# A change to a kernel

A Trainium2 kernel in raw Bass. Each change is traced through the code before it is run; then its result is given, and at the end why.

## The inputs

From the reference program:

~~~python
D_MODEL = 1024
BATCH = 1
SEQ = 512
DEPTH = 1
DEC_BATCH = 8
DEC_SEQ = 4
PAST_LEN = 4096
PAGE_SIZE = 128
SC_DIM = D_MODEL
SC_CONV_W = 3
SSD_EXPAND = 2
SSD_INNER = SSD_EXPAND * D_MODEL
SSD_HEADDIM = 64
SSD_HEADS = SSD_INNER // SSD_HEADDIM
SSD_GROUPS = 4
SSD_STATE = 128
SSD_CONV_W = 4
SSD_CONV_DIM = SSD_INNER + 2 * SSD_GROUPS * SSD_STATE
SSD_CHUNK = 128
MEM_LEN = 256
MEM_HEADS = 4
MEM_HEAD_DIM = D_MODEL // MEM_HEADS
MEM_DIM = MEM_HEADS * MEM_HEAD_DIM
N_BRANCHES = 3
IN_SIZES = (SC_DIM, SC_DIM, SC_DIM, SSD_INNER, SSD_CONV_DIM, SSD_HEADS, MEM_DIM, N_BRANCHES * D_MODEL)
IN_PROJ_DIM = 3 * SC_DIM + SSD_INNER + SSD_CONV_DIM + SSD_HEADS + MEM_DIM + N_BRANCHES * D_MODEL
N_EXP_GROUPS = 4
EXP_PER_GROUP = 8
N_EXPERTS = N_EXP_GROUPS * EXP_PER_GROUP
EXP_TOPK = 2
EXP_FF = 512
MOE_BLOCK = 128
ALPHA = (2 * DEPTH) ** 0.25
BETA = (8 * DEPTH) ** -0.25
LN_EPS = 1e-5
RMS_EPS = 1e-6
kernel_name = "hybrid_sconv_ssd_memxattn_hiermoe_deepnorm_step"
~~~

The reference program's inputs, by name, type and shape:

~~~text
x_prompt: float32 [1, 512, 1024]
x_sample: float32 [8, 4, 1024]
mem_prompt: float32 [1, 256, 1024]
cache_mem_k: float32 [1, 8, 256, 4, 256]
cache_mem_v: float32 [1, 8, 256, 4, 256]
state_sconv: float32 [1, 8, 2, 1024]
state_ssd_conv: float32 [1, 8, 3, 3072]
state_ssd: float32 [1, 8, 32, 64, 128]
w_in: float32 [1, 1024, 12320]
w_sconv: float32 [1, 3, 1024]
w_sconv_out: float32 [1, 1024, 1024]
w_ssd_conv: float32 [1, 4, 3072]
b_ssd_conv: float32 [1, 3072]
ssd_dt_bias: float32 [1, 32]
ssd_a_log: float32 [1, 32]
ssd_d: float32 [1, 32]
ssd_norm_w: float32 [1, 2048]
w_ssd_out: float32 [1, 2048, 1024]
w_mem_k: float32 [1, 1024, 1024]
w_mem_v: float32 [1, 1024, 1024]
w_mem_out: float32 [1, 1024, 1024]
w_o: float32 [1, 1024, 1024]
ln1_g: float32 [1, 1024]
ln1_b: float32 [1, 1024]
w_router_grp: float32 [1, 1024, 4]
b_router_grp: float32 [1, 4]
w_router_exp: float32 [1, 1024, 32]
b_router_exp: float32 [1, 32]
w_exp_in: float32 [1, 32, 1024, 1024]
w_exp_out: float32 [1, 32, 512, 1024]
ln2_g: float32 [1, 1024]
ln2_b: float32 [1, 1024]
~~~

## The kernel

This version passes the check below. Parts that the changes do not touch are left out, as marked.

~~~python
from contextlib import ExitStack, contextmanager
import concourse.bass as bass
from concourse import mybir
F32 = mybir.dt.float32
F32R = mybir.dt.float32r
I32 = mybir.dt.int32
U32 = mybir.dt.uint32
ALU = mybir.AluOpType
ACT = mybir.ActivationFunctionType
AX = mybir.AxisListType
ds = bass.ds
P = 128
# ... lines 13 to 20 left out
INNER, HEADS, HD, GROUPS, NS = 2048, 32, 64, 4, 128
# ... lines 22 to 24 left out
CT = XT + 2 * GROUPS
CHUNKS = SEQ // P
# ... lines 27 to 35 left out
N_X, N_S, N_Z, N_B, N_A, N_KV, N_M, N_O = 24, 32, 16, 24, 16, 16, 16, 8
DENSE = N_X + N_S + N_Z + N_B + N_A + N_KV + N_M + N_O
STEPS = GROUPS * CHUNKS
# ... lines 39 to 68 left out
def build(nc, A):
    with ExitStack() as ctx:
        at = [nc.sbuf_base + 31 & ~31]
        def place(name, shape, dt=F32, base=None):
# ... lines 73 to 76 left out
            where = at[0] if base is None else base
            if base is None:
# ... lines 79 to 105 left out
        xh = place("xh", [P, KT, T], F32R, r_x)
        xl = place("xl", [P, KT, T], F32R, r_x + KT * T * 4)
# ... lines 108 to 126 left out
        cvnew = place("cvnew", [P, CT, NSEQ + 1, 3], F32, t0 + 2304)
# ... lines 128 to 209 left out
        before = small_tile("before", [P, TT + 1, NE])
# ... lines 211 to 242 left out
        evac = sem("evac")
        tmp_free = sem("tmp_free")
        dve_c, pool_c = sem("dve_c"), sem("pool_c")
        x_hi, x_lo = sem("x_hi"), sem("x_lo")
        dt_mm, dt_v, dt_a, acs_st = sem("dt_mm"), sem("dt_v"), sem("dt_a"), sem("acs_st")
        pads, silu_done = sem("pads"), sem("silu_done")
# ... lines 249 to 252 left out
        stored = sem("stored")
        sm_in, sa, sb_, sst_in, sst_pe, sst_add, sst_out = (
            sem("sm_in"), sem("sa"), sem("sb_"), [sem(f"sst_in{i}") for i in range(3)], sem("sst_pe"),
            sem("sst_add"), [sem("sst_out0"), sem("sst_out1")])
        dt_v1, sst_y, sm_btok = sem("dt_v1"), sem("sst_y"), sem("sm_btok")
        s_free, s_bc, e_in, cm_ready = sem("s_free"), sem("s_bc"), sem("e_in"), sem("cm_ready")
        names = ("z_prod sq_done ss_done rms_mm rst yn_ready yh_done yl_done prod ah_done al_done spill a_vc_in mem_vc_in mem_hi mem_lo kv_a mkT_mm mkT_v "
                 "kv_st kvb_in0 kvb_in1 kvb_in2 sc_mm sm_neg sm_exp sm_p pt_mm pt_a o_mm o_hi o_lo s_own g_done kvb_used "
                 "mg_t mg_a mg_v xt_in ln_in o_bank o_tile xpre ln_sd ln_add x1_st tr_mm tr_a lg_mm r1_v r1_a r2_v rank_mm in_v "
                 "tab_mm slot_v gi_v xT_mm xg_hi xg_lo sil h_v hT_mm hT_hi hT_lo y_ev0 y_ev1 "
                 "g_in0 g_in1 sc_out0 sc_out1 cur cur_ov fin_in0 fin_in1 fin_in2 fin_in3 gate_v gd_a f_mm f_v f_a f_sd f_p f_st ov_p on").split()
        Z = {n_: sem("z_" + n_) for n_ in names}
        eraw_in = [sem(f"eraw_in{i}") for i in range(ERAW)]
        S0, U0, n, u = {}, {}, 0, 0
        for name, slabs, units in (("X", N_X, 24), ("S", N_S, 32), ("Z", N_Z, 16), ("B", N_B, 16), ("A", N_A, 16),
                                   ("KV", N_KV, 0), ("M", N_M, 16), ("O", N_O, 0)):
            S0[name], U0[name] = n, u
            n, u = n + slabs, u + units
        ident = cst[:, C_ID:C_ID + P]
        tri = cst[:, C_TRI:C_TRI + P]
        ones = cst[:, C_ONE:C_ONE + P]
        mean = cst[:, C_MEAN:C_MEAN + P]
        def ix(b, i=None, k=0):
            return b if i is None else i * k + b
        def fills(b, i=None, k=0):
            return 16 * (b // RING + 1) if i is None else i * (16 * k // RING) + 16 * (b // RING + 1)
        def prompt_sample(flat, pad):
            w = LS + pad
            return flat[:, pad:pad + SEQ], flat[:, pad + SEQ:pad + SEQ + NSEQ * w].rearrange("p (b l) -> p b l", l=w)[:, :, pad:]
        def by_seq(ap):
            return ap.rearrange("p (b l) -> p b l", l=LS)
        block = ctx.enter_context(nc.Block())
        @block.sync
        def _(sp_):
            def load(b, i=None, k=0):
                sp_.wait_ge(w_lo, ix(b + 1, i, k))
                src = A["slabs"][b] if i is None else A["slabs"][ds(ix(b, i, k), 1)].rearrange("o p n -> p (o n)")
                sp_.dma_start(raw[:, b % RING], src).then_inc(raw_in[b % RING], 16)
            def load_x(c):
                sp_.dma_start(xraw[:, 2 * c:2 * c + 2], A["xT"][:, 2 * c:2 * c + 2]).then_inc(x_in[c], 16)
            load_x(0)
            load(0)
            load_x(1)
            load_x(2)
            load_x(3)
            load(1)
            sp_.dma_start(wcv[:], A["wcv"]).then_inc(in_sem["conv"], 16)
            sp_.dma_start(cvprev[:], A["cvprev"]).then_inc(in_sem["conv"], 16)
            load(2)
            load(3)
            sp_.dma_start(wdt[:], A["wdt"]).then_inc(in_sem["dt"], 16)
            sp_.dma_start(dtb[:, 0], A["dt_bias"].partition_broadcast(P)).then_inc(in_sem["dt"], 16)
            sp_.dma_start(dtb[:, 1], A["a_log"].partition_broadcast(P)).then_inc(in_sem["dt"], 16)
            sp_.dma_start(cst[:], A["cst"]).then_inc(in_sem["cst"], 16)
            sp_.dma_start(wsc[:], A["wsc"]).then_inc(in_sem["conv"], 16)
            sp_.dma_start(sprev[:], A["sprev"]).then_inc(in_sem["conv"], 16)
            sp_.dma_start(normw[:], A["normw"]).then_inc(in_sem["norm"], 16)
            for half in range(2):
                sp_.dma_start(dskip[HD * half:HD * half + HD, :],
                              A["d_skip"][half].partition_broadcast(HD)
                              ).then_inc(in_sem["norm"], 16)
# ... lines 314 to 326 stand in the diff
                              ).then_inc(bc_in[it % 2], 16)
            def load_ef(it):
                g, c = divmod(it, CHUNKS)
                e = g * (CHUNKS - 1) + c - 1
                cols = A["acs"][HG * g:HG * g + HG, c * P:c * P + P].rearrange("(t two) l -> two t l", two=2)
                for half in range(2):
                    sp_.dma_start(Ef[HD * half:HD * half + HD, e % 2], cols[half].partition_broadcast(HD)).then_inc(ef_in[e % 2], 16)
            def spill(j):
                sp_.wait_ge(Z["al_done"], j + 1)
                sp_.dma_start(A["ahd"][j], tmp[:, HI_SLOT[j % 2], 0:T]).then_inc(Z["spill"], 16)
                sp_.dma_start(A["ald"][j], tmp[:, LO_SLOT[j % 2], 0:T]).then_inc(Z["spill"], 16)
            def store_h(g):
                sp_.wait_ge(grp_done, CHUNKS * (g + 1))
# ... lines 340 to 345 stand in the diff
                if it + 2 < STEPS:
                    sp_.wait_ge(mexp, it + 1)
                    load_bc(it + 2)
                if it % 4 == 0 and it:
                    spill(it // 2 - 1)
                    store_h(it // 4 - 1)
                load(b + RING)
                if it % 4 == 2:
                    spill(it // 2 - 1)
                if it + 2 < STEPS and (it + 2) % CHUNKS:
                    sp_.wait_ge(grp_done, it + 1)
                    load_ef(it + 2)
                load(b + RING + 1)
            sp_.wait_ge(grp_done, STEPS)
            cols = A["acs"][:, SEQ:T]
            sp_.dma_start(M_s[:], cols.partition_broadcast(SAMP)).then_inc(sm_in, 16)
            for half in range(2):
                sp_.dma_start(E_s[HD * half:HD * half + HD],
                              cols.rearrange("(t two) l -> two t l", two=2)[half].partition_broadcast(HD)
                              ).then_inc(e_in, 16)
            spill(KT - 1)
            store_h(GROUPS - 1)
            sp_.dma_start(A["snew"], snew[:]).then_inc(stored, 16)
            sp_.wait_ge(stored, 96)
            def load_h(b, half):
                if b >= 3:
                    sp_.wait_ge(sst_out[half], 16 * (b - 2))
                sp_.dma_start(hs[2 * (b % 3) + half][:], A["h0"][b][:, half * D:half * D + D]).then_inc(sst_in[b % 3], 16)
            def store_hs(b, half):
                sp_.wait_ge(sst_add, GROUPS * b + 2 * half + 2)
                sp_.dma_start(A["h_sample"][b][:, half * D:half * D + D], hs[2 * (b % 3) + half][:]).then_inc(sst_out[half], 16)
            for b in range(2):
                load_h(b, 0)
                load_h(b, 1)
            for z in range(N_Z):
                b = z - GROUPS - 1
                load(S0["Z"] + RING + z)
                if b == 0:
                    sp_.wait_ge(sb_, GROUPS)
                if 0 <= b < NSEQ - 2:
                    load_h(b + 2, 0)
                    load_h(b + 2, 1)
                if 0 <= b < NSEQ:
                    store_hs(b, 0)
                    store_hs(b, 1)
            def stream(first, count, k):
                with sp_.Fori(0, count // k) as i:
                    for m in range(k):
                        load(first + m, i, k)
            stream(S0["B"] + RING, N_B, 4)
            sp_.wait_ge(Z["spill"], 32 * KT)
            sp_.wait_ge(w_free, RING + S0["A"] - 1)
            sp_.dma_start(ah[:].bitcast(F32), A["ahd"].rearrange("k p t -> p k t")).then_inc(Z["a_vc_in"], 16)
            sp_.wait_ge(w_free, RING + S0["A"])
            sp_.dma_start(al[:].bitcast(F32), A["ald"].rearrange("k p t -> p k t")).then_inc(Z["a_vc_in"], 16)
            sp_.dma_start(memraw[:], A["memT"]).then_inc(Z["mem_vc_in"], 16)
            stream(S0["A"] + RING, N_A + N_KV, 4)
            sp_.wait_ge(Z["kv_a"], 1)
            sp_.dma_start(A["mk"].rearrange("(m p) d -> p m d", p=P), mk[:]).then_inc(stored, 16)
            sp_.wait_ge(Z["kv_a"], 3)
            sp_.dma_start(A["mv"].rearrange("(m p) d -> p m d", p=P), mv[:]).then_inc(Z["kv_st"], 16)
# ... lines 407 to 436 left out
            def eload(slot, src, wait=None):
                if wait is not None:
# ... lines 439 to 449 left out
            def eload_pair(e, base, i, k, parity):
                for m in range(ESLAB):
                    b = base + m
                    src = (w1, m, e) if m < KT else (w2, m - KT, e - 1)
                    src = src[0][src[2], src[1]] if i is None else src[0][ds(src[2], 1), src[1]].rearrange("o p n -> p (o n)")
# ... lines 455 to 495 left out
            sp_.wait_ge(stored, 112)
            sp_.wait_ge(Z["kv_st"], 16)
        @block.tensor
        def _(pe):
            pe.sem_inc(w_free, RING)
            def slab_unit(b, ub, sh, sl, i=None, k=0, ku=0, first=True, last=True, koff=0):
                pe.wait_ge(w_lo, ix(b + RING + 1, i, k))
                if first:
                    pe.wait_ge(evac, ix(ub + 1, i, ku))
                s = b % RING
                for kk in range(KT):
                    col = slice(kk * P, kk * P + P)
                    for m, (w, x) in enumerate(((wh, sh), (wh, sl), (wl, sh))):
                        for half in range(2):
                            r = nc.tensor.matmul(ps[:, 2 * (ub % 2) + half, 0:HT], w[:, s, col],
                                                 x[:, koff + kk, half * HT:half * HT + HT],
                                                 start=first and kk == 0 and m == 0,
                                                 stop=last and kk == KT - 1 and m == 2)
                r.then_inc(w_free, 1)
            def first_unit():
                pe.wait_ge(w_lo, RING + 1)
                for kk in range(KT):
                    if kk % 2 == 0:
                        pe.wait_ge(x_lo, kk // 2 + 1)
                    for m, (w, x) in enumerate(((wh, xh), (wh, xl), (wl, xh))):
                        for half in range(2):
                            r = nc.tensor.matmul(ps[:, half, 0:HT], w[:, 0, kk * P:kk * P + P], x[:, kk, half * HT:half * HT + HT],
                                                 start=kk == 0 and m == 0, stop=kk == KT - 1 and m == 2)
                r.then_inc(w_free, 1)
            first_unit()
            for m in range(1, 3):
                slab_unit(m, m, xh, xl)
            pe.wait_ge(in_sem["dt"], 48)
            for half in range(2):
                for kk in range(KT):
                    at_ = HEADS * (kk % 4)
                    r = nc.tensor.matmul(ps[at_:at_ + HEADS, 4 + half, 0:HT], wdt[:, kk], xraw[:, kk, half * HT:half * HT + HT],
                                         start=kk < 4, stop=kk >= 4)
            r.then_inc(dt_mm, 1)
            slab_unit(3, 3, xh, xl)
            pe.wait_ge(dt_a, 1)
            for t in range(TT):
                n_ = P if t < CHUNKS else SAMP
                for copy in range(1 if t < CHUNKS else 3):
                    at_ = copy * SAMP
                    r = nc.tensor.matmul(ps[at_:at_ + n_, 4, HEADS * t:HEADS * t + HEADS], dpart[:, t * P:t * P + n_],
                                         wdt[:, KT], start=True, stop=True)
            r.then_inc(dt_mm, 1)
            for m in range(4, 6):
                slab_unit(m, m, xh, xl)
            pe.wait_ge(in_sem["cst"], 16)
            pe.wait_ge(dt_v, 1)
            suf = cst[:, C_SUF:C_SUF + P]
            tri_s, suf_s = cst[0:SAMP, C_STRIS:C_STRIS + SAMP], cst[0:SAMP, C_SUFS:C_SUFS + SAMP]
            da, da_s, own = da_tok[:, 0:CHUNKS].rearrange("p c h -> p (c h)"), da_tok[0:SAMP, CHUNKS], HEADS * CHUNKS
            nc.tensor.matmul(ps[:, 5, 0:own], tri, da, start=True, stop=True)
            nc.tensor.matmul(ps[:, 6, 0:own], suf, da, start=True, stop=True)
            nc.tensor.matmul(ps[:, 7, 0:own], ones, da, start=True, stop=True)
            for t in range(CHUNKS):
                nc.tensor.matmul(ps[0:HEADS, 4, t * P:t * P + P], da_tok[:, t], tri, start=True, stop=True)
            nc.tensor.matmul(ps[0:SAMP, 5, own:own + HEADS], tri_s, da_s, start=True, stop=True)
            for copy in range(3):
                nc.tensor.matmul(ps[copy * SAMP:copy * SAMP + SAMP, 6, own:own + HEADS], suf_s, da_s, start=True, stop=True)
            nc.tensor.matmul(ps[0:HEADS, 5, 256:256 + SAMP], da_s, tri_s, start=True, stop=True)
            pe.wait_ge(dt_v, 2)
            nc.tensor.matmul(ps[:, 7, 128:128 + NSEQ * HEADS], ones[0:SAMP], da_seq[0:SAMP].rearrange("p b h -> p (b h)"),
                             start=True, stop=True).then_inc(dt_mm, 1)
            for m in range(6, 8):
                slab_unit(m, m, xh, xl)
            with pe.Fori(0, (N_X - 8) // 4) as i:
                for m in range(8, 12):
# ... lines 567 to 572 stand in the diff
                bT, cT = BC[:, g, at_], BC[:, GROUPS + g, at_]
                if c == 0:
                    pe.wait_ge(silu_done, 2 + 2 * GROUPS + GT * (g + 1))
                if it:
                    pe.wait_ge(grp_done, it)
                for j in range(GT):
                    nc.tensor.transpose(ps[:, 4, j * P:j * P + P], xs[:, g * GT + j, at_], ident)
                nc.tensor.transpose(ps[:, 6, 0:P], bT, ident)
                r = nc.tensor.matmul(ps[:, 5, 0:P], bT, cT, start=True, stop=True)
                if c:
                    for j in range(GT):
# ... lines 584 to 590 stand in the diff
                    nc.tensor.matmul(ps[HD * (h % 2):HD * (h % 2) + HD, 6, (h // 2) * P:(h // 2) * P + P],
# ... lines 592 to 598 stand in the diff
                for j in range(GT):
                    for copy in range(3):
                        nc.tensor.matmul(ps[copy * SAMP:copy * SAMP + SAMP, 4, j * P:j * P + P], xs[:, g * GT + j, SEQ:T], ident,
                                         start=True, stop=True)
                for copy in range(3):
                    nc.tensor.matmul(ps[copy * SAMP:copy * SAMP + SAMP, 5, 0:P], BCs[:, g], ident, start=True, stop=True)
                nc.tensor.matmul(ps[0:SAMP, 5, P:P + SAMP], BCs[:, g], BCs[:, GROUPS + g], start=True, stop=True).then_inc(sa, 1)
            def sample_out(g):
                pe.wait_ge(mready, STEPS + g + 1)
                for h in range(HG):
                    col = (g * GT + h // 2) * SAMP
                    r = nc.tensor.matmul(ps[HD * (h % 2):HD * (h % 2) + HD, 6, col:col + SAMP],
                                         xdt_s[0:SAMP, h * HD:h * HD + HD], M_s[:, g * HG + h], start=True, stop=True)
                r.then_inc(sb_, 1)
            def state_y(b):
                pe.wait_ge(sst_in[b % 3], 32 * (b // 3 + 1))
                pe.wait_ge(cm_ready, b + 1)
                for g in range(GROUPS):
                    r = nc.tensor.matmul(ps[SAMP * g:SAMP * g + SAMP, 7, :], Cm[:, b % 2, g],
                                         hs[2 * (b % 3) + g // 2][:, g % 2 * HG * HD:(g % 2 + 1) * HG * HD], start=b == 0, stop=b == NSEQ - 1)
                r.then_inc(sst_y, 1)
            def state_add(b, g):
                n_ = GROUPS * b + g
                pe.wait_ge(sm_btok, b + 1)
                if n_ >= 2:
                    pe.wait_ge(sst_add, n_ - 1)
                nc.tensor.matmul(ps[:, 4 + g % 2, :], btok_m[:, b % 2, g * NS:g * NS + NS], xdtd_s[:, g], start=True, stop=True
                                 ).then_inc(sst_pe, 1)
            def z_part(z, k0, k1):
                b, u = S0["Z"] + z, U0["Z"] + z
                if k0 == 0:
                    pe.wait_ge(w_lo, b + RING + 1)
                    pe.wait_ge(evac, u + 1)
                for kk in range(k0, k1):
                    for m, (w, x) in enumerate(((wh, xh), (wh, xl), (wl, xh))):
                        for half in range(2):
                            r = nc.tensor.matmul(ps[:, 2 * (u % 2) + half, 0:HT], w[:, b % RING, kk * P:kk * P + P],
                                                 x[:, kk, half * HT:half * HT + HT],
                                                 start=kk == 0 and m == 0, stop=kk == KT - 1 and m == 2)
                if k1 == KT:
                    r.then_inc(w_free, 1)
            def z_unit(z):
                z_part(z, 0, KT)
            z_unit(0)
            pe.wait_ge(grp_done, STEPS)
            pe.wait_ge(s_bc, 1)
            sample_in(0)
            for g in range(GROUPS):
                z_unit(g + 1)
                sample_out(g)
                if g + 1 < GROUPS:
                    sample_in(g + 1)
            pe.wait_ge(xdtd_ready, STEPS + GROUPS)
            for b in range(NSEQ):
                z = GROUPS + 1 + b
                state_y(b)
                z_part(z, 0, 1)
                state_add(b, 0)
                z_part(z, 1, 3)
                state_add(b, 1)
                z_part(z, 3, 6)
# ... lines 660 to 670 left out
            def mean_square(g, bank):
                pe.wait_ge(tmp_free, RING + U0["Z"] + (N_Z if g == 3 else N_Z - 2))
# ... lines 673 to 675 left out
            for j in range(KT):
                slab_unit(S0["B"] + j, U0["B"] + j, xh, xl)
# ... lines 678 to 683 left out
            for j in range(KT):
                b, u = S0["B"] + KT + 2 * j, U0["B"] + KT + j
                slab_unit(b, u, yh, yl, last=False)
                if j == 0:
                    pe.wait_ge(Z["yl_done"], XT)
                slab_unit(b + 1, u, yh, yl, first=False, koff=KT)
            with pe.Fori(0, N_A // 4) as i:
                for m in range(4):
                    if m == 2:
                        pe.wait_ge(Z["a_vc_in"], 32)
                    src = (ah, al) if m >= 2 else (xh, xl)
                    slab_unit(S0["A"] + m, U0["A"] + m, *src, i, 4, 4)
# ... lines 696 to 701 left out
            pe.wait_ge(evac, 2 + U0["M"])
# ... lines 703 to 717 left out
            pe.wait_ge(tmp_free, RING + U0["M"])
            pe.wait_ge(Z["mkT_v"], 1)
            pe.wait_ge(evac, 2 + U0["M"])
            NIT = MH * CHUNKS
            def gate_part(k, k0, k1):
                b, u = S0["M"] + k, U0["M"] + k
# ... lines 724 to 726 left out
                for kk in range(k0, k1):
                    for m, (w, x) in enumerate(((wh, xh), (wh, xl), (wl, xh))):
# ... lines 729 to 818 left out
            for m in range(KT):
                slab_unit(S0["M"] + KT + m, U0["M"] + KT + m, oh, ol)
            pe.wait_ge(evac, 2 + U0["M"] + N_M)
# ... lines 822 to 891 left out
            def turn_x(n_, s, i=None, k=0, fill=None):
                pe.wait_ge(Z[f"g_in{s}"], fill if fill is not None else ix(16 * (n_ // 2 + 1), i, 16))
# ... lines 894 to 931 left out
            def step(e, s, b, i=None):
                k, kb = (2, 2 * ESLAB) if i is not None else (0, 0)
# ... lines 934 to 975 left out
        def _(act):
# ... lines 977 to 989 left out
            def high_x(c):
                act.wait_ge(x_in[c], 16)
                nc.scalar.activation(xh[:, 2 * c:2 * c + 2], xraw[:, 2 * c:2 * c + 2, 0:T], ACT.Copy).then_inc(x_hi, 1)
            high_x(0)
            split(0)
            for c in range(1, 4):
                high_x(c)
            split(1)
            def conv_in(m, dst, first, i=None):
                u = first + m
                take(u, u, i, 4, 4)
                slot, pr = tmp[:, m % RING], pair(m)
                nc.scalar.activation(slot[:, 3:3 + HT], pr[:, 0], ACT.Copy)
                nc.scalar.activation(slot[:, 3 + HT:3 + SEQ], pr[:, 1, 0:SEQ - HT], ACT.Copy)
                nc.scalar.activation(prompt_sample(slot, 3)[1][:, :, :], by_seq(pr[:, 1, SEQ - HT:HT]), ACT.Copy).then_inc(evac, 1)
                split(u + 2, i, 4)
                act.wait_ge(tmp_free, ix(u + 5, i, 4))
                row = cv[:, m % 2]
                out = dst[:, m] if i is None else dst[:, ds(ix(m, i, 4), 1)].rearrange("p o t -> p (o t)")
                nc.scalar.activation(out[:, 0:SEQ], row[:, 0:SEQ], ACT.Silu)
                nc.scalar.activation(by_seq(out[:, SEQ:T]),
                                     row[:, SEQ + 3:SEQ + 3 + NSEQ * 7].rearrange("p (b l) -> p b l", l=7)[:, :, 0:LS],
                                     ACT.Silu).then_inc(silu_done, 1)
            for m in range(3):
                conv_in(m, BC, 0)
            act.wait_ge(dt_mm, 1)
            nc.scalar.activation(dpart[:].rearrange("p (h t) -> p h t", h=2), ps[:, 4:6, 0:HT], ACT.Copy).then_inc(dt_a, 1)
            conv_in(3, BC, 0)
            act.wait_ge(dt_v1, 1)
            nc.scalar.activation(sp[:, 1], sp[:, 0], ACT.Exp, scale=-1.0)
            act.wait_ge(in_sem["dt"], 48)
            nc.scalar.activation(small[:, 0:HEADS], dtb[:, 1], ACT.Exp).then_inc(dt_a, 1)
            act.wait_ge(dt_v1, 2)
            nc.scalar.activation(sp[:, 3], sp[:, 2], ACT.Ln).then_inc(dt_a, 1)
            conv_in(4, BC, 0)
            conv_in(5, BC, 0)
            act.wait_ge(dt_mm, 3)
            nc.scalar.activation(dte_tok[:, 0:CHUNKS], ps[:, 6, 0:CHUNKS * HEADS].rearrange("p (c h) -> p c h", h=HEADS), ACT.Exp)
            nc.scalar.activation(dte_tok[0:S3, CHUNKS], ps[0:S3, 6, CHUNKS * HEADS:TT * HEADS], ACT.Exp)
            nc.scalar.activation(dec[:], ps[:, 7, 0:CHUNKS * HEADS].rearrange("p (c h) -> p c h", h=HEADS), ACT.Exp)
            nc.scalar.activation(decs[:], ps[:, 7, 128:128 + NSEQ * HEADS].rearrange("p (b h) -> p b h", h=HEADS), ACT.Exp
                                 ).then_inc(dt_a, 1)
            conv_in(6, BC, 0)
            conv_in(7, BC, 0)
            with act.Fori(0, XT // 4) as i:
                for m in range(4):
                    conv_in(m, xs, 2 * GROUPS, i)
            def decays(it):
                g, c = divmod(it, CHUNKS)
                if c:
                    e = g * (CHUNKS - 1) + c - 1
                    act.wait_ge(ef_in[e % 2], 32 * (e // 2 + 1))
                    nc.scalar.activation(Ef[:, e % 2], Ef[:, e % 2], ACT.Exp)
                act.wait_ge(bc_in[it % 2], 16 * (it // 2 + 1))
                if it >= 2:
                    act.wait_ge(pe_b, it - 1)
                for h in range(HG):
                    r = nc.scalar.activation(Mt[:, it % 2, h], bc[:, it % 2, h], ACT.Relu, scale=-1.0,
                                             bias=acs_tok[:, c, g * HG + h:g * HG + h + 1])
                r.then_inc(seg, 1)
            def decays_exp(it):
                act.wait_ge(seg, it + 1)
                nc.scalar.activation(Mt[:, it % 2], Mt[:, it % 2], ACT.Exp, scale=-1.0).then_inc(mexp, 1)
            def evacuate_s(r, k):
                b, u = S0["S"] + 8 * k + r, U0["S"] + 8 * k + r
                if r < 6:
                    if r == 5:
                        act.wait_ge(Z["spill"], 32 * (2 * k + 1))
                    if r == 2 and k:
                        act.wait_ge(Z["spill"], 32 * 2 * k)
                    evacuate(b, u, ACT.Copy)
                else:
                    act.wait_ge(w_free, b + RING + 1)
                    nc.scalar.activation(q[:, 2 * k + r - 6].rearrange("p (h t) -> p h t", h=2), pair(u), ACT.Copy).then_inc(evac, 1)
            def high_a(j):
                u = U0["S"] + 8 * (j // 2) + 3 * (j % 2)
                act.wait_ge(Z["prod"], j + 1)
                if j % 2:
                    act.wait_ge(Z["spill"], 32 * j)
                nc.scalar.activation(tmp[:, HI_SLOT[j % 2], 0:T].bitcast(F32R), tmp[:, (u + 2) % RING, 0:T], ACT.Copy
                                     ).then_inc(Z["ah_done"], 1)
            act.wait_ge(dt_v, 3)
            decays(0)
            decays_exp(0)
            for it in range(STEPS):
                b, k, r = S0["S"] + 2 * it, it // 4, 2 * (it % 4)
                act.wait_ge(pe_a, it + 1)
                nc.scalar.activation(btok[:], ps[:, 6, 0:P], ACT.Copy).then_inc(btok_ready, 1)
                if it + 1 < STEPS:
                    decays(it + 1)
                split(b + 2)
                if it + 1 < STEPS:
                    decays_exp(it + 1)
                evacuate_s(r, k)
                if it % 4 == 3:
                    high_a(2 * k + 1)
                split(b + 3)
                evacuate_s(r + 1, k)
                if it % 4 == 1:
                    high_a(2 * k)
            act.wait_ge(Z["spill"], 32 * KT)
            act.wait_ge(e_in, 32)
            nc.scalar.activation(E_s[:], E_s[:], ACT.Exp)
            act.wait_ge(seg, STEPS + 1)
            nc.scalar.activation(M_s[:], M_s[:], ACT.Exp).then_inc(mexp, 1)
            act.wait_ge(s_bc, 1)
            def square(z):
                act.wait_ge(Z["z_prod"], z + 1)
                out = tmp[:, z % RING, 0:SEQ] if z % GT else ssum[:, z // GT, 0:SEQ]
                nc.scalar.activation(out, xs[:, z, 0:SEQ], ACT.Square).then_inc(Z["sq_done"], 1)
            for z in range(N_Z):
                b, u = S0["Z"] + z, U0["Z"] + z
                take(b, u)
                nc.scalar.activation(zs[:, z], pair(u)[:, 1, HT - SAMP:HT], ACT.Silu)
                nc.scalar.activation(tmp[:, z % RING, 0:T].rearrange("p (h t) -> p h t", h=2), pair(u), ACT.Silu).then_inc(evac, 1)
                split(b + 2)
                if z:
                    square(z - 1)
            def high_y(j):
                act.wait_ge(Z["yn_ready"], j + 1)
                nc.scalar.activation(yh[:, j], xs[:, j], ACT.Copy).then_inc(Z["yh_done"], 1)
            def log_rms(g, bank):
                act.wait_ge(Z["rms_mm"], g + 1)
                nc.scalar.activation(rst[:, g, 0:SEQ], ps[:, bank, :], ACT.Ln, bias=small[:, 40:41]).then_inc(Z["rst"], 1)
            square(N_Z - 1)
            act.wait_ge(tmp_free, RING + U0["Z"] + N_Z)
            for g in range(3):
                log_rms(g, 4 + g)
            for b in range(2):
                act.wait_ge(sst_out[b], 32 * NSEQ // 2)
            for j in range(KT):
                b, u = S0["B"] + j, U0["B"] + j
# ... lines 1122 to 1134 left out
            for j in range(KT):
                b, u = S0["B"] + KT + 2 * j, U0["B"] + KT + j
# ... lines 1137 to 1139 left out
            for m in range(N_A):
                b, u = S0["A"] + m, U0["A"] + m
# ... lines 1142 to 1158 left out
            act.wait_ge(tmp_free, RING + U0["M"])
            act.wait_ge(Z["kv_a"], 3)
            act.wait_ge(stored, 112)
# ... lines 1162 to 1175 left out
            for k in range(KT):
                b, u, h = S0["M"] + k, U0["M"] + k, k // 2
# ... lines 1178 to 1203 left out
            for m in range(KT):
                b, u = S0["M"] + KT + m, U0["M"] + KT + m
# ... lines 1206 to 1248 left out
            def y_out(n_, s, bend, i=None, k=0, kb=0, fill=None):
                act.wait_ge(w_free, ix(RING + bend + 1, i, kb))
                if fill is not None or n_ >= 2:
                    act.wait_ge(Z[f"sc_out{s}"], fill if fill is not None else ix(16 * (n_ // 2), i, 16))
# ... lines 1253 to 1260 left out
            def astep(e, s, b, i=None, first=False):
                k, kb = (2, 2 * ESLAB) if i is not None else (0, 0)
# ... lines 1263 to 1312 left out
        def _(pool):
            pool.wait_ge(in_sem["conv"], 64)
            with pool.Fori(0, CT // 4) as i:
                for m in range(4):
# ... lines 1317 to 1322 left out
                    nc.gpsimd.memset(slot[:, 0:3], 0.0).then_inc(pads, 1)
                    pool.wait_ge(evac, ix(m + 3, i, 4))
                    new = cvnew[:, tile].rearrange("p o b l -> p (o b) l")
                    nc.gpsimd.tensor_copy(new[:, 0], slot[:, SEQ:SEQ + 3])
                    nc.gpsimd.tensor_copy(new[:, 1:NSEQ + 1], seqs[:, :, LS:w]).then_inc(pads, 1)
# ... lines 1328 to 1336 left out
            def gather(n_, s, i=None, k=0, wait=True):
                if wait:
                    pool.wait_ge(Z["xT_mm"], ix(n_ - 1, i, k))
                col = slice(n_, n_ + 1) if i is None else ds(ix(n_, i, k), 1)
                nc.gpsimd.tensor_copy(curg[:, s:s + 1], gidx[:, col]).then_inc(Z["cur"], 1)
            def gather_go(s, cnt):
                if cnt is not None:
                    pool.wait_ge(Z["cur"], cnt)
                    pool.sem_inc(Z["on"], 1)
                nc.gpsimd.indirect_dma_start(out=xg[:, s], out_offset=None, in_=A["x1d"],
                                             in_offset=bass.IndirectOffsetOnAxis(ap=gidx[:, s:s + 1] if cnt is None else curg[:, s:s + 1],
                                                                                 axis=0),
                                             bounds_check=T - 1, oob_is_err=False).then_inc(Z[f"g_in{s}"], 16)
            def scatter(n_, s, cnt, i=None, k=0):
                pool.wait_ge(Z["y_ev0"], ix(n_ + 2, i, k))
                pool.wait_ge(Z["y_ev1"], ix(n_ + 2, i, k))
                col = slice(n_, n_ + 1) if i is None else ds(ix(n_, i, k), 1)
# ... lines 1354 to 1394 left out
                                         in_=yb[:, 0], in_offset=None, bounds_check=2 * T - 1, oob_is_err=False
                                         ).then_inc(Z["sc_out0"], 16)
            pool.wait_ge(Z["sc_out1"], 16 * (NE // 2))
            pool.wait_ge(Z["sc_out0"], 16 * (NE // 2 + 1))
            pool.sem_inc(Z["ov_p"], 1)
        @block.vector
        def _(dve):
            c_ = Count(dve, dve_c)
            v = nc.vector
            dve.sem_inc(w_lo, RING)
            dve.sem_inc(tmp_free, RING)
            dve.sem_inc(silu_done, 2)
            def low(b, i=None, k=0):
                dve.wait_ge(w_hi, ix(b + 1, i, k))
                s = b % RING
                v.tensor_tensor(wl[:, s], raw[:, s], wh[:, s].bitcast(F32), ALU.subtract).then_inc(w_lo, 1)
            W = TT * HEADS
            def low_x(c):
                dve.wait_ge(x_hi, c + 1)
                v.tensor_tensor(xl[:, 2 * c:2 * c + 2], xraw[:, 2 * c:2 * c + 2, 0:T], xh[:, 2 * c:2 * c + 2].bitcast(F32),
                                ALU.subtract).then_inc(x_lo, 1)
            low_x(0)
            low(0)
            for c in range(1, 4):
                low_x(c)
            low(1)
            def steps():
                dve.wait_ge(dt_mm, 2)
                dve.wait_ge(in_sem["dt"], 48)
                dve.wait_ge(in_sem["cst"], 16)
                bias = dtb[:, 0].unsqueeze(1).to_broadcast([P, TT, HEADS])
                s3 = [sp[:, n_].rearrange("p (c h) -> p c h", h=HEADS) for n_ in range(6)]
                c_.done(v.tensor_tensor(s3[5], ps[:, 4, 0:W].rearrange("p (c h) -> p c h", h=HEADS), bias, ALU.add))
                c_.sync()
                v.scalar_tensor_tensor(sp[:, 0], sp[:, 5], -1.0, sp[:, 5], ALU.mult, ALU.max).then_inc(dt_v1, 1)
                dve.wait_ge(dt_a, 2)
                v.tensor_scalar(sp[:, 2], sp[:, 1], 1.0, None, ALU.add).then_inc(dt_v1, 1)
                dve.wait_ge(dt_a, 3)
                dve.wait_ge(dt_v1, 2)
                c_.done(v.tensor_scalar(sp[:, 4], sp[:, 2], -1.0, 1e-30, ALU.add, ALU.add))
                c_.sync()
                c_.done(v.reciprocal(sp[:, 2], sp[:, 4]))
                c_.sync()
                c_.done(v.scalar_tensor_tensor(sp[:, 3], sp[:, 3], 1e-30, sp[:, 2], ALU.add, ALU.mult))
                c_.sync()
                c_.done(v.tensor_tensor(sp[:, 3], sp[:, 3], sp[:, 1], ALU.mult))
                c_.sync()
                c_.done(v.scalar_tensor_tensor(dt_tok[:].rearrange("p c h -> p (c h)"), sp[:, 5], 0.0, sp[:, 3], ALU.max, ALU.add))
                c_.sync()
                v.scalar_tensor_tensor(da_tok[:], dt_tok[:], -1.0, small[:, 0:HEADS].unsqueeze(1).to_broadcast([P, TT, HEADS]),
                                       ALU.mult, ALU.mult).then_inc(dt_v, 1)
                dve.wait_ge(dt_v, 1)
                v.tensor_tensor(da_seq[0:SAMP], da_tok[0:SAMP, CHUNKS].unsqueeze(1).to_broadcast([SAMP, NSEQ, HEADS]),
                                cst[0:SAMP, C_BM:C_BM + NSEQ].unsqueeze(2).to_broadcast([SAMP, NSEQ, HEADS]), ALU.mult).then_inc(dt_v, 1)
            def sums():
                dve.wait_ge(dt_mm, 3)
                v.tensor_copy(acs_tok[:, 0:CHUNKS], ps[:, 5, 0:CHUNKS * HEADS].rearrange("p (c h) -> p c h", h=HEADS))
                v.tensor_copy(acs_tok[0:SAMP, CHUNKS], ps[0:SAMP, 5, CHUNKS * HEADS:W])
                v.tensor_copy(acsT[:, 0:SEQ], ps[0:HEADS, 4, 0:SEQ])
                v.tensor_copy(acsT[:, SEQ:T], ps[0:HEADS, 5, 256:256 + SAMP]).then_inc(dt_v, 1)
            def conv(m, i=None):
# ... lines 1456 to 1468 stand in the diff
            for m in range(4):
                conv(m)
            steps()
            conv(4)
            conv(5)
            sums()
            conv(6)
            conv(7)
            with c_.loop((CT - 8) // 4, 12) as i:
                for m in range(8, 12):
                    conv(m, i)
            dve.wait_ge(in_sem["norm"], 48)
            dve.wait_ge(silu_done, 2 + CT)
            dve.wait_ge(acs_st, 16)
            dve.wait_ge(stored, 16)
            c_.done(v.memset(up[:, 0:2], 0.0))
            as8 = lambda ap: ap.rearrange("p (h d) -> p h d", h=HG)
            def triple(j):
                u = U0["S"] + 8 * (j // 2) + 3 * (j % 2)
                return u, u + 1, u + 2
            def conv_a(j):
                uc, ux, _ = triple(j)
                tc, tx = tmp[:, uc % RING], tmp[:, ux % RING]
                dve.wait_ge(evac, 2 + ux + 1)
                pr, se = prompt_sample(up[:], 2)
                w, n_ = LS + 2, UP3 - 2
                seqs = up[:, SEQ + 2:UP3].rearrange("p (b l) -> p b l", l=w)
                row, w_ = vrow[:, 0:n_], lambda k: wsc[:, j, k:k + 1]
                v.tensor_tensor(pr, tc[:, 0:SEQ], tx[:, 0:SEQ], ALU.mult)
                c_.done(v.tensor_tensor(se, by_seq(tc[:, SEQ:T]), by_seq(tx[:, SEQ:T]), ALU.mult))
                c_.done(v.tensor_copy(seqs[:, :, 0:2], sprev[:, j]))
                c_.sync()
                dve.sem_inc(tmp_free, 1)
                c_.done(v.tensor_scalar(row, up[:, 2:2 + n_], w_(2), None, ALU.mult))
                c_.sync()
                c_.done(v.scalar_tensor_tensor(row, up[:, 1:1 + n_], w_(1), row, ALU.mult, ALU.add))
                c_.sync()
                c_.done(v.scalar_tensor_tensor(row, up[:, 0:n_], w_(0), row, ALU.mult, ALU.add))
                v.tensor_copy(snew[:, j, 0], up[:, SEQ:SEQ + 2])
                c_.done(v.tensor_copy(snew[:, j, 1:NSEQ + 1], seqs[:, :, LS:w]))
                c_.sync()
            def product_a(j):
                ub = triple(j)[2]
                t_, w = tmp[:, ub % RING], LS + 2
                dve.wait_ge(evac, 2 + ub + 1)
                v.tensor_tensor(t_[:, 0:SEQ], t_[:, 0:SEQ], vrow[:, 0:SEQ], ALU.mult)
                v.tensor_tensor(by_seq(t_[:, SEQ:T]), by_seq(t_[:, SEQ:T]),
                                vrow[:, SEQ + 2:SEQ + 2 + NSEQ * w].rearrange("p (b l) -> p b l", l=w)[:, :, 0:LS], ALU.mult
                                ).then_inc(Z["prod"], 1)
            def low_a(j):
                ub = triple(j)[2]
                dve.wait_ge(Z["ah_done"], j + 1)
                v.tensor_tensor(tmp[:, LO_SLOT[j % 2], 0:T].bitcast(F32R), tmp[:, ub % RING, 0:T], tmp[:, HI_SLOT[j % 2], 0:T], ALU.subtract
                                ).then_inc(Z["al_done"], 1)
                dve.sem_inc(tmp_free, 2)
            for it in range(STEPS):
                g, c = divmod(it, CHUNKS)
                s, b, k, at_ = it % 2, S0["S"] + 2 * it, it // 4, slice(c * P, c * P + P)
                of8 = lambda t_: t_[:, c, g * HG:g * HG + HG].unsqueeze(2).to_broadcast([P, HG, HD])
                dve.wait_ge(pe_a, it + 1)
# ... lines 1529 to 1555 left out
                else:
# ... lines 1557 to 1559 left out
                    if g >= 2:
                        dve.wait_ge(stored, 16 + 16 * (g - 1))
# ... lines 1562 to 1572 left out
            dve.wait_ge(grp_done, STEPS)
# ... lines 1574 to 1578 left out
            def z_product(z):
                dve.wait_ge(evac, 2 + U0["Z"] + z + 1)
                v.tensor_tensor(xs[:, z, 0:SEQ], xs[:, z, 0:SEQ], tmp[:, z % RING, 0:SEQ], ALU.mult).then_inc(Z["z_prod"], 1)
            def z_sum(z):
                dve.wait_ge(Z["sq_done"], z + 1)
                if z:
                    dve.wait_ge(tmp_free, RING + U0["Z"] + z)
# ... lines 1586 to 1594 left out
            def sample(g):
# ... lines 1596 to 1599 left out
                if g:
                    dve.wait_ge(sb_, g)
                    dve.wait_ge(xdtd_ready, STEPS + g)
# ... lines 1603 to 1610 left out
                dve.wait_ge(mexp, STEPS + 1)
# ... lines 1612 to 1711 left out
            for j in range(KT):
                b, u = S0["B"] + KT + 2 * j, U0["B"] + KT + j
# ... lines 1714 to 1717 left out
            for m in range(N_A):
                b, u = S0["A"] + m, U0["A"] + m
# ... lines 1720 to 1771 left out
            dve.wait_ge(tmp_free, RING + U0["M"])
# ... lines 1773 to 1812 left out
            for m in range(KT):
                b, u = S0["M"] + KT + m, U0["M"] + KT + m
# ... lines 1815 to 1972 left out
            def y_out(n_, s, bend, i=None, k=0, kb=0, fill=None):
                dve.wait_ge(w_free, ix(RING + bend + 1, i, kb))
                if fill is not None or n_ >= 2:
                    dve.wait_ge(Z[f"sc_out{s}"], fill if fill is not None else ix(16 * (n_ // 2), i, 16))
# ... lines 1977 to 1984 left out
            def dstep(e, s, b, i=None, first=False):
                k, kb = (2, 2 * ESLAB) if i is not None else (0, 0)
# ... lines 1987 to 2044 left out
SHAPES = {"mk": (MEM, D), "mv": (MEM, D), "snew": (P, KT, NSEQ + 1, 2), "cvnew": (P, CT, NSEQ + 1, 3),
          "h_prompt": (P, HEADS * HD), "h_sample": (NSEQ, P, HEADS * HD), "y": (T, D)}
def kernel(**inputs):
# ... lines 2048 to 2050 left out
    I = {k: np.asarray(v)[0] if np.asarray(v).ndim and k not in ("x_prompt", "x_sample", "mem_prompt") else np.asarray(v)
         for k, v in inputs.items()}
# ... lines 2053 to 2119 left out
    A, arrays = {}, {}
    for name, a in ins.items():
        arrays["in_" + name] = np.ascontiguousarray(a)
        A[name] = nc.dram_tensor("in_" + name, a.shape, mybir.dt.from_np(a.dtype), kind="ExternalInput").ap()
    for name, shape in SHAPES.items():
        A[name] = nc.dram_tensor("out_" + name, shape, F32, kind="ExternalOutput").ap()
# ... lines 2126 to 2138 left out
    cv_p, cv_s = state(R["cvnew"], lambda a: np.concatenate([a[..., 2 * GROUPS * NS:], a[..., :2 * GROUPS * NS]], -1))
# ... lines 2140 to 2143 left out
~~~

## The check

Each version is built for the chip and then run in the instruction-level simulator with its race detector on. The run must end, and the outputs must be finite and agree with the reference within bounds. A version can fail by a data race, a semaphore race, a deadlock, NaN or inf, wrong values, a read of memory that it has not written, or a refusal by the build. The simulator fills memory that was never written with NaN and refuses most reads of bytes that still belong to an earlier tile.

## Change 1, to the kernel above

~~~diff
--- before.py
+++ after.py
@@ -314,13 +314,11 @@
             with sp_.Fori(0, N_X // 4) as i:
                 for m in range(4):
                     load(RING + m, i, 4)
-            sp_.wait_ge(pads, 2 * N_X)
-            sp_.dma_start(A["cvnew"], cvnew[:]).then_inc(stored, 16)
             sp_.wait_ge(dt_v, 3)
             sp_.dma_start(A["acs"], acsT[:]).then_inc(acs_st, 16)
             sp_.wait_ge(acs_st, 16)
-            sp_.wait_ge(stored, 16)
             sp_.wait_ge(x_lo, 4)
+            sp_.wait_ge(dt_mm, 1)
             def load_bc(it):
                 g, c = divmod(it, CHUNKS)
                 sp_.dma_start(bc[:, it % 2], A["acs"][HG * g:HG * g + HG, c * P:c * P + P].partition_broadcast(P)
@@ -340,6 +338,9 @@
                 sp_.dma_start(A["h_prompt"][:, g * HG * HD:(g + 1) * HG * HD], hT[:, g % 2]).then_inc(stored, 16)
             load_bc(0)
             load_bc(1)
+            sp_.wait_ge(pads, 2 * N_X)
+            sp_.dma_start(A["cvnew"], cvnew[:]).then_inc(stored, 16)
+            sp_.wait_ge(stored, 16)
             load_ef(1)
             for it in range(STEPS):
                 b = S0["S"] + 2 * it
@@ -567,6 +568,7 @@
                     slab_unit(m, m, xh, xl, i, 4, 4)
             pe.wait_ge(dt_v, 3)
             pe.wait_ge(dt_a, 4)
+            slab_unit(S0["S"], U0["S"], xh, xl)
             for it in range(STEPS):
                 g, c = divmod(it, CHUNKS)
                 b, u, at_ = S0["S"] + 2 * it, U0["S"] + 2 * it, slice(c * P, c * P + P)
@@ -584,7 +586,7 @@
                         r = nc.tensor.matmul(ps[:, 7, j * P:j * P + P], hT[:, g % 2, j * P:j * P + P], cT,
                                              start=True, stop=True)
                 r.then_inc(pe_a, 1)
-                slab_unit(b, u, xh, xl)
+                slab_unit(b + 1, u + 1, xh, xl)
                 pe.wait_ge(mready, it + 1)
                 pe.wait_ge(btok_ready, it + 1)
                 for h in range(HG):
@@ -592,7 +594,8 @@
                                      xdt[:, h * HD:h * HD + HD], Mt[:, it % 2, h], start=True, stop=True)
                 pe.wait_ge(xdtd_ready, it + 1)
                 nc.tensor.matmul(ps[:, 4, :], btok[:], xdtd[:], start=True, stop=True).then_inc(pe_b, 1)
-                slab_unit(b + 1, u + 1, xh, xl)
+                if it + 1 < STEPS:
+                    slab_unit(b + 2, u + 2, xh, xl)
             def sample_in(g):
                 if g:
                     pe.wait_ge(s_free, g)
@@ -1456,13 +1459,14 @@
                 slot, out, n_ = tmp[:, m % RING], cv[:, m % 2, 0:UP4 - 3], UP4 - 3
                 w = lambda k: wcv[:, m, k:k + 1] if i is None else wcv[:, ds(ix(m, i, 4), 1), k]
                 dve.wait_ge(evac, ix(m + 3, i, 4))
-                dve.wait_ge(pads, 2 * m + 2 if i is None else i * 8 + 2 * m + 2)
+                dve.wait_ge(pads, 2 * m + 1 if i is None else i * 8 + 2 * m + 1)
                 dve.wait_ge(silu_done, ix(m + 1, i, 4))
                 c_.done(v.tensor_scalar(out, slot[:, 3:3 + n_], w(3), w(4), ALU.mult, ALU.add))
                 for k in (2, 1):
                     c_.sync()
                     c_.done(v.scalar_tensor_tensor(out, slot[:, k:k + n_], w(k), out, ALU.mult, ALU.add))
                 c_.sync()
+                dve.wait_ge(pads, 2 * m + 2 if i is None else i * 8 + 2 * m + 2)
                 v.scalar_tensor_tensor(out, slot[:, 0:n_], w(0), out, ALU.mult, ALU.add).then_inc(tmp_free, 1)
                 low(m + 2, i, 4)
             dve.wait_ge(in_sem["conv"], 64)
~~~

### Trace

1. Hunks.
 - SP: the `cvnew` store and its waits (`pads` 48, `stored` 16) move to after `load_bc(0)`, `load_bc(1)`; `dt_mm >= 1` is added.
 - PE: slab S0["S"] is issued before the 16-trip loop.
 - PE: slab b+1 follows `pe_a`.
 - PE: slab b+2 follows `pe_b`, except on trip 15. Banks 0-3, `w_free`, `w_lo`, `evac`.
 - DVE `conv`: three taps wait for `pads` 2m+1, the last for 2m+2. Buffers `tmp`, `cv`.

2. RING. `tmp_free` starts at RING and `conv_in` waits u+5 for unit u's release, so RING = 4. `slab_unit` waits evac u+1; DVE takes m+3 for "unit m evacuated", so evac carries an initial 2 and unit u needs units through u-2.

3. Slab coverage. The prologue does S0+0. Trip 0 does +1, +2; trip 7 (b=+14) does +15, +16; trip 15 (b=+30) does only +31. That is 32 slabs in order, each once, then `z_unit(0)`. Consumers waiting `w_free >= b+RING+1` still count the right slab.

4. Does the prologue slab hang? It needs w_lo 29, meaning low(24). `conv(22)` runs `low(m + 2)` = low(24). It needs evac 25, unit 22 evacuated, which `conv_in` does. It closes.

5. Can slab b+1 at trip it hang? It needs low(b+1) and unit u-1. ACT trip it-1 runs `split(b + 3)` (this slab) and then `evacuate_s(r + 1, k)`, which needs slab b-1, issued mid trip it-1. Nothing printed there waits on later PE work of trip it. The DVE lows for this loop are left out; X ends at low(25), so trip 0 needs +2 and +3 to keep the old sequence going.

6. Can slab b+2 hang before the next `pe_a`? It needs unit u and low(b+2). ACT trip it waits `pe_a` it+1 (issued), `decays(it+1)` waits `pe_b` it (issued), then `split(b + 2)`, then `evacuate_s(r, k)` on slab b, already done. Its raw load is SP trip it-1, gated by mexp it and older spills or stores. Unit 26 at trip 1 waits its tmp slot and, for k > 0, spill 64k; SP issues spill(2k-1) at trip 4k. If tmp_free came only from DVE trip it+1, the old `split(b+3)`, behind that evacuation, would also starve the low sequence. The exact DVE placement is left out; printed lines show no cycle.

7. PSUM. Unit u+2 reuses unit u's banks 2*(u%2)+half; its evac wait u+3 covers unit u. Scan matmuls use banks 4-7, and the next trip's transposes still wait `grp_done`. Start flags are per unit, in its own banks. No collision.

8. Did an ordering vanish because slab b+1 no longer implies `pe_b`? `btok` is rewritten after pe_a it+2, later in PE order than the matmul reading it; the Trainium skill says matmuls complete in program order. `Mt` reuse waits `pe_b` explicitly. `tmp` rewrites go through `Z["spill"]` and `high_a` through `Z["prod"]`. Closed for these buffers.

9. DVE taps. Do taps k=3,2,1 read bytes Pool has not written? `nc.gpsimd.memset(slot[:, 0:3], 0.0).then_inc(pads, 1)` is increment 2m+1. The sequence pads from `cvprev` must come in the lines before it, left out. After the increment Pool only reads `slot` and writes `cvnew`. Each Q7 core takes its instructions in order, so the memset's completion on all cores covers its predecessors. For m=0 the waits are 1 then 2; in the dynamic loop i=3, m=11, 24+23=47 then 48. Only Pool raises `pads`. The interior comes from evac m+3.

10. Is the slot released too early? `tmp_free` is raised by the last tap, now behind pads 2m+2, so Pool's `cvnew` reads are over. Pool's second increment needs only evac m+3, already required by DVE. `c_` counts stay at 3 per conv, 12 per dynamic trip. Closed.

11. Early `load_bc`. What lies under `bc`? Placement is left out. The waits name the two late readers of `xraw`: `low_x` through x_lo 4 and the dt matmul through `dt_mm` 1; x_hi precedes x_lo. `dt_v` 3 already implies dt_mm 3. The `acs` write is awaited by acs_st 16 before `bc` reads it.

12. `cvnew` against later writers. The store still waits pads 48, and `load_ef(1)` stays behind stored 16. DVE waits stored 16 before `up` and `vrow`. ACT's `decays(0)` loses the stored 16 implied by `bc_in`, so `Mt` and `btok` may be written while the store is reading; whether they share `cvnew`'s bytes at t0+2304 stands in left-out lines. `stored` keeps 16 first, so later thresholds (96, 112) do not move.

13. Forecast. No printed line gives a cycle, an early read or a miscount. The riskiest new access is `load_bc` filling `bc` during the convolutions, closed for `xraw` by `sp_.wait_ge(dt_mm, 1)` with x_lo 4; the remaining exposure is a data race from unseen overlap of `bc`, `Mt` or `btok`. A pass is expected.

Verdict before the run: it passes the check (chance of passing: 77 in 100).

### Result

The version failed with a data race.

~~~text
RaceCondition: Single-core race (core 0)
WRITE(tmp_65) without proper synchronization with prior op READ(tmp_65) which is DVE instruction #216, but this WRITE is only synchronized with DVE instructions through #215.
Prior Instruction I-11617 : DVE TensorTensor wait:S[z_ah_done]>=2 out=[dt.float32r@tmp_65_set+1728:[[2304, 128], [1, 544]]] in=[dt.float32@tmp_65_set+576:[[2304, 128], [1, 544]], dt.float32@tmp_65_set+1152:[[2304, 128], [1, 544]]] op=AluOpType.subtract  update:S[z_al_done]++1
Current Instruction I-9252 : ACT Activation wait:S[tmp_free]>=34 out=[dt.float32@tmp_65_set+576:[[2304, 128], [1, 544]]] in=[dt.float32@ps_set+1024:[[4096, 128], [512, 2], [1, 272]], 0, 1, 0] func=ActivationFunctionType.Copy  update:S[evac]++1
~~~

## Trying a fix

The prior instruction is `low_a(1)`: it reads unit 29 in slot 1 (+576), with `HI_SLOT[1]` at +1152 and output at +1728. The current ACT write is unit 33, also slot 1. Its `tmp_free` 34 is RING plus 30 releases: 24 from the convolutions and three from each of j = 0 and 1. The last two come from `dve.sem_inc(tmp_free, 2)`, which can fire before the DVE subtract completes. Formerly slab b+1 followed `mready` and `xdtd_ready` of trip 4, later DVE work; the moved `slab_unit(b + 1, u + 1, xh, xl)` removes that cover. The spill wait starts only at r = 2. The release must follow `al_done` j+1. Waiting in `low_a` mends every odd j at the release itself; printed `conv_a` already synchronises before its `sem_inc`.

~~~diff
--- before.py
+++ after.py
@@ -1525,4 +1525,5 @@
                 v.tensor_tensor(tmp[:, LO_SLOT[j % 2], 0:T].bitcast(F32R), tmp[:, ub % RING, 0:T], tmp[:, HI_SLOT[j % 2], 0:T], ALU.subtract
                                 ).then_inc(Z["al_done"], 1)
+                dve.wait_ge(Z["al_done"], j + 1)
                 dve.sem_inc(tmp_free, 2)
             for it in range(STEPS):
~~~

The wait makes both releases follow the completed subtract, so `tmp_free` 34 covers the read of slot 1; units 41 and 49 are covered alike. Only that subtract raises `al_done`, once per j, so the wait depends on no later work and adds no cycle. No count or space changes. A second lost ordering around `q` or later scan buffers, hidden in left-out lines, remains possible, but the mechanism here is direct, so a pass is likely. Chance of passing: 85 in 100.

The patched version passed the check.

The run confirms that the late release closes this race; no chip ran the patched version. The wait also holds later DVE issue until each `low_a` subtract has completed, even for even j, where the spill waits already protect the slots. That `mready` and `xdtd_ready` were later DVE work is guessed from left-out lines.

## Why change 1 failed

The rule that decides the case comes from the Trainium skill's PSUM page: an increment that the sequencer carries out by itself waits for earlier instructions to be dispatched, not to complete. Before the change, the place of slab b+1 behind the scan's waits most likely protected slot 1 (the DVE trip lines are partly left out). A chip could overwrite the operand during the read and spoil `ald`; how likely that timing is was not run.

The trace in hindsight. Step 8 went wrong. It asked which orderings vanish with `pe_b`, then closed `tmp` with "`tmp` rewrites go through `Z["spill"]`". The printed `evacuate_s` waits for spill only at `r == 5` and at `r == 2 and k`; r == 1 has no such wait. Listing r = 0 to 5 with slots and their previous occupants would have led to the bare `dve.sem_inc(tmp_free, 2)`, which is printed.

Step 10 checked the release of `tmp` only in `conv`, where the increment is attached to the last tap, and never looked at the detached ones. Step 6 is right that the spill wait of `64k` holds only for k > 0: it first applies to unit 34 in trip 5, one unit after the faulty write. Step 13 inherits the gap: it names the unseen overlap of `bc`, `Mt` or `btok` as the remaining exposure, while the race in `tmp` could be found from the printed `evacuate_s` and `low_a`. The exposure of `Mt` and `btok` to the `cvnew` store in step 12 is also in the patched version, so the checker did not object there.

To carry over. When a matmul group is moved ahead of a wait on another engine's results, list each buffer its evacuation overwrites and check that the release is attached to the last reader or follows a wait for it, or that another wait, such as the one for the spill, puts the overwrite after that reader. A bare `sem_inc` after that reader does not by itself prove it finished.
